# A change to a kernel

A Trainium2 kernel in Tile. Each change is traced through the code before it is run; then its result is given, and at the end why.

## The inputs

From the reference program:

~~~python
D_MODEL = 1024
BATCH = 1
SEQ = 1024
DEPTH = 1
CHUNK = 64
HEAD_DIM = 64
MIX_WIDTH = D_MODEL
A_HEADS = (MIX_WIDTH // 2) // HEAD_DIM
A_KV_HEADS = 2
A_GROUP = A_HEADS // A_KV_HEADS
A_WINDOW = 128
A_BAND_CHUNKS = -(-A_WINDOW // CHUNK) + 1
B_HEADS = (MIX_WIDTH - A_HEADS * HEAD_DIM) // HEAD_DIM
B_LEFT_CHUNKS = 8
B_BAND_CHUNKS = B_LEFT_CHUNKS + 1
B_MAX_REL = 128
D_FF = 4 * D_MODEL
EPS = 1e-6
NEG_INF = -1e30
QA_W = A_HEADS * HEAD_DIM
KA_W = A_KV_HEADS * HEAD_DIM
QB_W = B_HEADS * HEAD_DIM
PROJ_W = QA_W + 2 * KA_W + 3 * QB_W
kernel_name = "hybrid_swa_sink_chunk_relpos_block"
_drawn_inputs = setup_inputs
def setup_inputs(seed: int = 0) -> dict:
    key = jax.random.key(seed)
    ks = jax.random.split(key, 13)
    f32 = jnp.float32
    def nrm(k, shape, scale):
        return jax.random.normal(k, shape, f32) * scale
    return {
        "x": nrm(ks[0], (BATCH, SEQ, D_MODEL), 1.0),
        "norm1_g": 1.0 + nrm(ks[1], (DEPTH, D_MODEL), 0.02),
        "w_in": nrm(ks[2], (DEPTH, D_MODEL, PROJ_W), D_MODEL ** -0.5),
        "sinks_a": nrm(ks[3], (DEPTH, A_HEADS), 0.5),
        "rel_bias_b": nrm(ks[4], (DEPTH, B_HEADS, 2 * B_MAX_REL + 1), 0.1),
        "out_norm_a_g": 1.0 + nrm(ks[5], (DEPTH, QA_W), 0.02),
        "out_norm_b_g": 1.0 + nrm(ks[6], (DEPTH, QB_W), 0.02),
        "w_out": nrm(ks[7], (DEPTH, MIX_WIDTH, D_MODEL), MIX_WIDTH ** -0.5),
        "norm2_g": 1.0 + nrm(ks[8], (DEPTH, D_MODEL), 0.02),
        "w_ff1": nrm(ks[9], (DEPTH, D_MODEL, D_FF), D_MODEL ** -0.5),
        "w_ff2": nrm(ks[10], (DEPTH, D_FF, D_MODEL), D_FF ** -0.5),
        "final_norm_g": 1.0 + nrm(ks[11], (D_MODEL,), 0.02),
    }
def setup_inputs(seed=0):
    import zlib
    import numpy as np
    out = dict(_drawn_inputs(seed))
    spreads = {}
    factors = {'out_norm_a_g': 5.267, 'out_norm_b_g': 5.081, 'norm2_g': 3.961, 'final_norm_g': 2.823}
    for name, (base, spread) in spreads.items():
        noise = np.random.default_rng([zlib.crc32(name.encode()), seed]).standard_normal(out[name].shape)
        drawn = base * np.exp(spread * noise) if base else spread * noise
        out[name] = __import__('jax').numpy.asarray(drawn.astype(out[name].dtype))
    for name, factor in factors.items():
        out[name] = (out[name] * factor).astype(out[name].dtype)
    return out
~~~

## The kernel

This version passes the check below.

~~~python
from contextlib import ExitStack
import concourse.bass as bass
import concourse.tile as tile
from concourse import mybir
from concourse._compat import with_exitstack
from concourse.masks import make_identity
F32 = mybir.dt.float32
F32R = mybir.dt.float32r
AF = mybir.ActivationFunctionType
ALU = mybir.AluOpType
PSUM = bass.MemoryType.PSUM
DRAM = bass.MemoryType.DRAM
P = 128
SEQ = 1024
D = 1024
NK = D // P
TB = SEQ // P
HALF = 512
DFF = 4096
NF = DFF // P
HD = 64
EPS = 1e-6
NEG = -1e30
BIG = 3e38
QA0, KA0, VA0, QB0, KB0, VB0 = 0, 512, 640, 768, 1280, 1792
NPAGES = 18
FG = 2
@with_exitstack
def kernel_body(
    ctx: ExitStack,
    tc: tile.TileContext,
    x: bass.AP,
    norm1_g: bass.AP,
    w_in: bass.AP,
    sinks: bass.AP,
    relb: bass.AP,
    dist: bass.AP,
    og: bass.AP,
    w_out: bass.AP,
    norm2_g: bass.AP,
    w_ff1: bass.AP,
    w_ff2: bass.AP,
    final_g: bass.AP,
    out: bass.AP,
):
    nc = tc.nc
    cp = ctx.enter_context(tc.tile_pool(name="cp", bufs=1))
    main = ctx.enter_context(tc.tile_pool(name="main", bufs=1))
    small = ctx.enter_context(tc.tile_pool(name="small", bufs=4))
    dp = ctx.enter_context(tc.tile_pool(name="dp", bufs=1, space=DRAM))
    def f(ap):
        return ap.bitcast(F32)
    def page(shape, name, dt=F32R):
        return main.tile(shape, dt, tag="pg", bufs=NPAGES, name=name)
    def stage(shape, name):
        return main.tile(shape, F32, tag="ws", bufs=2, name=name)
    ident = cp.tile([P, P], F32, name="ident")
    make_identity(nc, ident)
    ones = cp.tile([P, 1], F32, name="ones")
    nc.vector.memset(ones, 1.0)
    eps4 = cp.tile([P, 1], F32, name="eps4")
    nc.vector.memset(eps4, EPS / 4)
    nsink = cp.tile([P, 8], F32, name="nsink")
    psink = cp.tile([P, 8], F32, name="psink")
    ogc = cp.tile([P, 8], F32, name="ogc")
    def split_l(engine, lo, full, hi):
        engine.tensor_tensor(lo, full, f(hi), ALU.subtract)
    def rstd(ss, n, width, name):
        r = small.tile([P, width], F32, tag=f"rs{width}", name=f"r_{name}")
        u = small.tile([P, width], F32, tag=f"ru{width}", name=f"u_{name}")
        w = small.tile([P, width], F32, tag=f"rw{width}", name=f"w_{name}")
        q = small.tile([P, width], F32, tag=f"rq{width}", name=f"q_{name}")
        nc.scalar.activation(u, ss, AF.Sqrt, bias=eps4, scale=1.0 / (4 * n))
        nc.vector.tensor_scalar(w, ss, 1.0 / (4 * n), EPS / 4, ALU.mult, ALU.add)
        nc.vector.reciprocal(q, u)
        nc.vector.tensor_tensor(w, w, q, ALU.mult)
        nc.vector.tensor_tensor(w, w, u, ALU.add)
        nc.vector.reciprocal(r, w)
        return r
    def mm3(ps, a, b, start, stop):
        nc.tensor.matmul(ps, a[0], b[0], start=start, stop=False)
        nc.tensor.matmul(ps, a[0], b[1], start=False, stop=False)
        nc.tensor.matmul(ps, a[1], b[0], start=False, stop=stop)
    def load_weight(src, shape, name, low_engine):
        st = stage(shape, f"st_{name}")
        nc.sync.dma_start(st, src)
        w = page([P, 2] + list(shape[1:]), f"w_{name}")
        nc.scalar.activation(w[:, 0], st, AF.Copy)
        split_l(low_engine, w[:, 1], st, w[:, 0])
        return w
    def norm_transpose(src, r, gb, dst_h, dst_l, cols, psum, psum_tag, psum_bufs, tmp, name):
        nc.vector.scalar_tensor_tensor(tmp, src, r, gb, ALU.mult, ALU.mult)
        for g in range(2):
            tp = psum.tile([P, 4, P], F32, tag=psum_tag, bufs=psum_bufs, name=f"tp_{name}_{g}")
            for k in range(4):
                nc.tensor.transpose(tp[:, k, :], tmp[:, (4 * g + k) * P : (4 * g + k + 1) * P], ident)
            nc.scalar.activation(dst_h[g][:, :, cols], tp, AF.Copy)
            split_l(nc.vector, dst_l[g][:, :, cols], tp, dst_h[g][:, :, cols])
    def act_pages(name):
        return [[[page([P, 4, HALF], f"{name}_{t}{hl}{g}") for g in range(2)] for hl in range(2)] for t in range(2)]
    yd = dp.tile([8, P, SEQ], F32, name="yd")
    ap_ = ExitStack()
    at = ap_.enter_context(tc.tile_pool(name="at", bufs=1))
    aps = ap_.enter_context(tc.tile_pool(name="aps", bufs=1, space=PSUM))
    g1b = page([P, D], "g1b", F32)
    nc.scalar.dma_start(g1b, norm1_g.partition_broadcast(P))
    nT = []
    for tb in range(TB):
        xn = page([P, 2, D], f"xn{tb}", F32)
        nc.sync.dma_start(xn[:, 0], x[tb * P : (tb + 1) * P, :])
        ss = small.tile([P, 1], F32, tag="ss", name=f"ss1_{tb}")
        nc.scalar.activation(xn[:, 1], xn[:, 0], AF.Square, accum_out=ss)
        r = rstd(ss, D, 1, f"n1_{tb}")
        t, c = tb // 4, slice((tb % 4) * P, (tb % 4 + 1) * P)
        if tb % 4 == 0:
            nT.append([[page([P, 4, HALF], f"nT{t}{hl}{g}") for g in range(2)] for hl in range(2)])
        norm_transpose(xn[:, 0], r, g1b, nT[t][0], nT[t][1], c, aps, "T", 2, xn[:, 1], f"n1_{tb}")
        if tb == 0:
            nc.scalar.dma_start(psink, sinks.partition_broadcast(P))
            nc.scalar.dma_start(ogc, og)
            nc.vector.tensor_scalar(nsink, psink, -1.0, None, ALU.mult)
    dbase = at.tile([P, 2 * P], F32, name="dbase")
    nc.scalar.dma_start(dbase, dist)
    padF = [at.tile([P, 2, 2 * P], F32R, name=f"padF{i}") for i in range(2)]
    padL = [at.tile([P, 2, 2 * P], F32R, name=f"padL{i}") for i in range(2)]
    for i in range(2):
        nc.gpsimd.memset(f(padF[i][:, :, P:]), 0.0)
        nc.gpsimd.memset(f(padL[i][:, :, :P]), 0.0)
    pad_count = [0, 0]
    def in_proj(c0, kind, name, dst, low_engine):
        w = load_weight(w_in[:, c0 : c0 + P].rearrange("(k p) c -> p k c", p=P), [P, NK, P], name, low_engine)
        for t in range(2):
            ps = aps.tile([P, HALF], F32, tag="in", bufs=1, name=f"ip_{name}_{t}")
            for k in range(NK):
                n = [nT[t][hl][k // 4][:, k % 4, :] for hl in range(2)]
                mm3(ps, (w[:, 0, k, :], w[:, 1, k, :]), n, k == 0, k == NK - 1)
            st = at.tile([P, 2, HALF], F32R, tag="tst", bufs=2, name=f"ts_{name}_{t}")
            c = slice(t * HALF, (t + 1) * HALF)
            if kind == "v":
                nc.scalar.activation(f(st[:, 0]), ps, AF.Copy)
                tp = aps.tile([P, 4, 2, HD], F32, tag="T", bufs=2, name=f"vt_{name}_{t}")
                for b in range(4):
                    nc.tensor.transpose(tp[:, b].rearrange("p a c -> p (a c)"), f(st[:, 0, b * P : (b + 1) * P]), ident)
                hi = dst[:, 4 * t : 4 * t + 4, :, :HD]
                nc.scalar.activation(hi, tp, AF.Copy)
                split_l(nc.vector, dst[:, 4 * t : 4 * t + 4, :, HD:], tp, hi)
                continue
            if kind == "q":
                nc.scalar.activation(st[:, 0], ps, AF.Copy, scale=HD**-0.5)
                nc.vector.scalar_tensor_tensor(st[:, 1], ps, HD**-0.5, f(st[:, 0]), ALU.mult, ALU.subtract)
                for s in range(2):
                    for hl in range(2):
                        nc.sync.dma_start(f(dst[hl * HD : (hl + 1) * HD, s, c]), f(st[s * HD : (s + 1) * HD, hl]))
            else:
                nc.scalar.activation(st[:, 0], ps, AF.Copy)
                split_l(nc.vector, st[:, 1], ps, st[:, 0])
                for s in range(2):
                    for rep in range(2):
                        nc.sync.dma_start(f(dst[s][rep * HD : (rep + 1) * HD, :, c]), f(st[s * HD : (s + 1) * HD]))
    def new_q(name):
        return page([P, 2, SEQ], f"Q{name}")
    def new_k(name):
        return [page([P, 2, SEQ], f"K{name}{s}") for s in range(2)]
    def new_v(name):
        return page([P, TB, 2, 2 * HD], f"V{name}")
    def softmax_block(kind, i, Q, K, bias, h, name):
        back = 1 if kind == "A" else 4
        nb = min(i, back) + 1
        k0 = i - nb + 1
        n = nb * P
        S = aps.tile([P, 2, 512], F32, tag="S", bufs=2, name=f"S_{name}")
        if n > 512:
            parts = [(S[:, 0, :320], 0, 320), (S[:, 1, :320], 320, 320)]
        else:
            w = max(n, 2 * P)
            parts = [(S[:, 0, :w], 0, w)]
        for hl in range(2):
            for dst, o, w in parts:
                nc.tensor.matmul(
                    dst, Q[:, i * P : (i + 1) * P], K[:, hl, k0 * P + o : k0 * P + o + w],
                    start=hl == 0, stop=hl == 1,
                )
        pr = at.tile([P, 5 * P], F32, tag="P", bufs=4, name=f"P_{name}")
        nm = small.tile([P, 1], F32, tag="nm", name=f"nm_{name}")
        bs = bias[:, (back + 1 - nb) * P : (back + 1) * P]
        init = nsink[:, h : h + 1] if kind == "A" else BIG
        if n > 512:
            v = lambda a: a.rearrange("p (a b) -> p a b", a=2)
            nc.vector.tensor_tensor_reduce(v(pr[:, :n]), S[:, :, :320], v(bs), -1.0, init, ALU.add, ALU.min, nm)
        else:
            nc.vector.tensor_tensor_reduce(pr[:, :n], S[:, 0, :n], bs, -1.0, init, ALU.add, ALU.min, nm)
        sm = small.tile([P, 1], F32, tag="sm", name=f"sm_{name}")
        nc.scalar.activation(pr[:, :n], pr[:, :n], AF.Exp, bias=nm, scale=-1.0, accum_out=sm)
        if kind == "A":
            es = small.tile([P, 1], F32, tag="es", name=f"es_{name}")
            nc.scalar.activation(es, psink[:, h : h + 1], AF.Exp, bias=nm)
            nc.vector.tensor_tensor(sm, sm, es, ALU.add)
        rs = small.tile([P, 1], F32, tag="rc", name=f"rc_{name}")
        nc.vector.reciprocal(rs, sm)
        nc.gpsimd.tensor_scalar(pr[:, :n], pr[:, :n], rs, None, ALU.mult)
        return k0, pr
    def attend(kind, h, t, Q, K, V, bias, Y, row):
        back = 1 if kind == "A" else 4
        name = f"{kind}{h}_{t}"
        i0 = 4 * t
        pr = {i: softmax_block(kind, i, Q, K, bias, h, f"{name}_{i}") for i in range(i0, i0 + 4)}
        units = []
        for kb in range(max(0, i0 - back), i0 + 4):
            qs = range(max(kb, i0), min(kb + back, i0 + 3) + 1)
            if kind == "A" and len(qs) == 2 and units and len(units[-1]) == 1 and len(units[-1][0][1]) == 2:
                units[-1].append((kb, qs))
            else:
                units.append([(kb, qs)])
        av = aps.tile([P, HALF], F32, tag="av", bufs=1, name=f"av_{name}")
        first = True
        for u, unit in enumerate(units):
            tp = aps.tile([P, HALF], F32, tag="T", bufs=2, name=f"pt_{name}_{u}")
            col = 0
            spans = []
            for kb, qs in unit:
                lo = col
                for i in qs:
                    k0, pt = pr[i]
                    nc.tensor.transpose(tp[:, col : col + P], pt[:, (kb - k0) * P : (kb - k0 + 1) * P], ident)
                    col += P
                spans.append((kb, qs, lo, col))
            if col == P:
                kb, qs = unit[0]
                front = qs[0] == i0
                pads = padF if front else padL
                T = pads[pad_count[front] % 2]
                pad_count[front] += 1
                o = 0 if front else P
                c0 = 0 if front else HALF - 2 * P
                runs = [(kb, 0, 2 * P, c0)]
            else:
                T = at.tile([P, 2, HALF], F32R, tag="PT", bufs=2, name=f"T_{name}_{u}")
                o = 0
                runs = [(kb, lo, hi, (qs[0] - i0) * P) for kb, qs, lo, hi in spans]
            nc.scalar.activation(T[:, 0, o : o + col], tp[:, :col], AF.Copy)
            split_l(nc.vector, T[:, 1, o : o + col], tp[:, :col], T[:, 0, o : o + col])
            for kb, lo, hi, c0 in runs:
                for hl in range(2):
                    nc.tensor.matmul(
                        av[:, c0 : c0 + hi - lo], V[:, kb, :], T[:, hl, lo:hi],
                        start=first, stop=unit is units[-1] and hl == 1, skip_group_check=True,
                    )
                    first = False
        co = at.tile([P, HALF], F32, tag="co", bufs=1, name=f"co_{name}")
        nc.scalar.activation(co[HD:], av[HD:], AF.Copy)
        nc.vector.tensor_tensor(Y[row : row + HD, :], av[:HD, :], co[HD:], ALU.add)
    sq = {}
    tails = {}
    def attend_pair(kind, j, Q, Ks, Vs, spill):
        m = j if kind == "A" else 4 + j
        biases = []
        for s in range(2):
            h = 2 * j + s
            b = at.tile([P, 5 * P], F32, tag="bias", bufs=2, name=f"b_{kind}{h}")
            if kind == "A":
                nc.gpsimd.tensor_scalar(b[:, : 2 * P], dbase, 2.0 ** -(h + 1), None, ALU.mult)
            else:
                nc.sync.dma_start(b, relb[h])
                nc.gpsimd.memset(b[:HD, 5 * P - HD :], NEG)
                nc.gpsimd.memset(b[HD:, :HD], NEG)
            biases.append(b)
        if j == 0:
            sq[kind] = at.tile([P, SEQ], F32, tag="sq", bufs=1, name=f"sq{kind}")
        ys = []
        for t in range(2):
            Y = at.tile([P, HALF], F32, tag="Y", bufs=2, name=f"Y{m}_{t}")
            for s in range(2):
                attend(kind, 2 * j + s, t, Q[:, s], Ks[s], Vs[s], biases[s], Y, s * HD)
            acc = sq[kind][:, t * HALF : (t + 1) * HALF]
            if j == 0:
                nc.gpsimd.tensor_tensor(acc, Y, Y, ALU.mult)
            else:
                tmp = at.tile([P, HALF], F32, tag="sqt", bufs=1, name=f"sqt{m}_{t}")
                nc.gpsimd.tensor_tensor(tmp, Y, Y, ALU.mult)
                nc.gpsimd.tensor_tensor(acc, acc, tmp, ALU.add)
            nc.sync.dma_start(yd[m, :, t * HALF : (t + 1) * HALF], Y)
    def group_rstd(kind):
        ps = aps.tile([P, TB], F32, tag="in", bufs=1, name=f"ss_{kind}")
        for tb in range(TB):
            nc.tensor.matmul(ps[:, tb : tb + 1], sq[kind][:, tb * P : (tb + 1) * P], ones, start=True, stop=True)
        return rstd(ps, HALF, TB, f"g{kind}")
    dve, pool = nc.vector, nc.gpsimd
    KA, VA, Q = new_k("A"), new_v("A"), new_q("A0")
    in_proj(KA0, "k", "kA", KA, dve)
    in_proj(QA0, "q", "qA0", Q, dve)
    in_proj(VA0, "v", "vA", VA, pool)
    for j in range(4):
        s = j // 2
        attend_pair("A", j, Q, [KA[s], KA[s]], [VA[:, :, s, :]] * 2, True)
        if j < 3:
            Q = new_q(f"A{j + 1}")
            in_proj(QA0 + (j + 1) * P, "q", f"qA{j + 1}", Q, pool)
        else:
            Q, K, V = new_q("B0"), new_k("B0"), new_v("B0")
            in_proj(KB0, "k", "kB0", K, pool)
            in_proj(QB0, "q", "qB0", Q, pool)
            in_proj(VB0, "v", "vB0", V, pool)
    rA = group_rstd("A")
    for j in range(4):
        attend_pair("B", j, Q, K, [V[:, :, s, :] for s in range(2)], True)
        if j < 3:
            b = j + 1
            Q, K, V = new_q(f"B{b}"), new_k(f"B{b}"), new_v(f"B{b}")
            in_proj(KB0 + b * P, "k", f"kB{b}", K, pool)
            in_proj(QB0 + b * P, "q", f"qB{b}", Q, pool)
            in_proj(VB0 + b * P, "v", f"vB{b}", V, pool)
    rB = group_rstd("B")
    ap_.close()
    mp = ctx.enter_context(tc.tile_pool(name="mp", bufs=1))
    mps = ctx.enter_context(tc.tile_pool(name="mps", bufs=1, space=PSUM))
    g2b = mp.tile([P, D], F32, name="g2b")
    nc.scalar.dma_start(g2b, norm2_g.partition_broadcast(P))
    gfb = mp.tile([P, D], F32, name="gfb")
    nc.scalar.dma_start(gfb, final_g.partition_broadcast(P))
    hres = [page([P, 2, D], f"h{i}", F32) for i in range(4)]
    for tb in range(TB):
        nc.sync.dma_start(hres[tb // 2][:, tb % 2], x[tb * P : (tb + 1) * P, :])
    def load_y(m):
        st = stage([P, SEQ], f"sty{m}")
        nc.sync.dma_start(st, yd[m])
        y = page([P, 2, SEQ], f"y{m}")
        nc.scalar.activation(y[:, 0], st, AF.Copy, scale=ogc[:, m : m + 1])
        nc.vector.scalar_tensor_tensor(y[:, 1], st, ogc[:, m : m + 1], f(y[:, 0]), ALU.mult, ALU.subtract)
        return y
    n2T = []
    def norm2(tb):
        h = hres[tb // 2][:, tb % 2]
        tmp = mp.tile([P, D], F32, tag="n2", bufs=1, name=f"n2_{tb}")
        ss = small.tile([P, 1], F32, tag="ss", name=f"ss2_{tb}")
        nc.scalar.activation(tmp, h, AF.Square, accum_out=ss)
        r = rstd(ss, D, 1, f"n2_{tb}")
        t, c = tb // 4, slice((tb % 4) * P, (tb % 4 + 1) * P)
        if tb % 4 == 0:
            n2T.append([[page([P, 4, HALF], f"n2T{t}{hl}{g}") for g in range(2)] for hl in range(2)])
        norm_transpose(h, r, g2b, n2T[t][0], n2T[t][1], c, mps, "mm", 4, tmp, f"n2_{tb}")
    for grp, rr in ((0, rA), (1, rB)):
        ys, ws = [], []
        for m in range(4 * grp, 4 * grp + 4):
            ys.append(load_y(m))
            ws.append(load_weight(w_out[m * P : (m + 1) * P, :], [P, D], f"o{m}", pool))
        for tb in range(TB):
            h = hres[tb // 2][:, tb % 2]
            for dh in range(2):
                c = slice(dh * HALF, (dh + 1) * HALF)
                ps = mps.tile([P, HALF], F32, tag="mm", bufs=4, name=f"op_{grp}_{tb}_{dh}")
                for q in range(4):
                    y, w = ys[q], ws[q]
                    mm3(
                        ps, [y[:, hl, tb * P : (tb + 1) * P] for hl in range(2)], [w[:, hl, c] for hl in range(2)],
                        q == 0, q == 3,
                    )
                nc.vector.scalar_tensor_tensor(h[:, c], ps, rr[:, tb : tb + 1], h[:, c], ALU.mult, ALU.add)
            if grp == 1:
                norm2(tb)
    def ff1(fi):
        w = load_weight(w_ff1[:, fi * P : (fi + 1) * P].rearrange("(k p) c -> p k c", p=P), [P, NK, P], f"f1_{fi}", pool)
        u = page([P, 2, SEQ], f"u{fi}")
        for t in range(2):
            ps = mps.tile([P, HALF], F32, tag="mm", bufs=4, name=f"f1_{fi}_{t}")
            for k in range(NK):
                n = [n2T[t][hl][k // 4][:, k % 4, :] for hl in range(2)]
                mm3(ps, (w[:, 0, k, :], w[:, 1, k, :]), n, k == 0, k == NK - 1)
            c = slice(t * HALF, (t + 1) * HALF)
            rl = mp.tile([P, HALF], F32, tag="rl", bufs=2, name=f"rl_{fi}_{t}")
            nc.scalar.activation(rl, ps, AF.Relu)
            uf = mp.tile([P, HALF], F32, tag="uf", bufs=2, name=f"uf_{fi}_{t}")
            nc.vector.scalar_tensor_tensor(uf, ps, 0.0, rl, ALU.max, ALU.mult)
            nc.scalar.activation(u[:, 0, c], uf, AF.Copy)
            split_l(nc.vector, u[:, 1, c], uf, u[:, 0, c])
        return u
    def finish(tb):
        h = hres[tb // 2][:, tb % 2]
        tmp = mp.tile([P, D], F32, tag="n2", bufs=1, name=f"fo_{tb}")
        ss = small.tile([P, 1], F32, tag="ss", name=f"ssf_{tb}")
        nc.scalar.activation(tmp, h, AF.Square, accum_out=ss)
        r = rstd(ss, D, 1, f"nf_{tb}")
        nc.vector.scalar_tensor_tensor(tmp, h, r, gfb, ALU.mult, ALU.mult)
        nc.sync.dma_start(out[tb * P : (tb + 1) * P, :], tmp)
    for g in range(NF // FG):
        us, ws = [], []
        for fi in range(g * FG, (g + 1) * FG):
            us.append(ff1(fi))
            ws.append(load_weight(w_ff2[fi * P : (fi + 1) * P, :], [P, D], f"f2_{fi}", pool))
        for tb in range(TB):
            h = hres[tb // 2][:, tb % 2]
            ps = mps.tile([P, 2, HALF], F32, tag="f2", bufs=2, name=f"f2_{g}_{tb}")
            for dh in range(2):
                c = slice(dh * HALF, (dh + 1) * HALF)
                for q in range(FG):
                    u, w = us[q], ws[q]
                    mm3(
                        ps[:, dh], [u[:, hl, tb * P : (tb + 1) * P] for hl in range(2)], [w[:, hl, c] for hl in range(2)],
                        q == 0, q == FG - 1,
                    )
            nc.vector.tensor_tensor(h, ps.rearrange("p a b -> p (a b)"), h, ALU.add)
            if g == NF // FG - 1:
                finish(tb)
_INS = [
    "x", "norm1_g", "w_in", "sinks_a", "relb", "dist", "og", "w_out", "norm2_g", "w_ff1", "w_ff2", "final_norm_g",
]
def _lay_out(inputs):
    import numpy as np
    a = {n: np.ascontiguousarray(v) for n, v in inputs.items()}
    rel = a["rel_bias_b"][0]
    far = np.repeat(rel[:, 256:], 512, axis=1)
    ext = np.concatenate([far, rel[:, 255:0:-1]], axis=1)
    band = np.stack([ext[:, 127 - p : 127 - p + 640] for p in range(128)], axis=1)
    d = -np.abs(128 + np.arange(128)[:, None] - np.arange(256)[None, :]).astype(np.float32)
    d[:64, 192:] = NEG
    d[64:, :64] = NEG
    og = np.concatenate([a["out_norm_a_g"][0], a["out_norm_b_g"][0]]).reshape(8, 128).T
    lay = {
        "x": a["x"][0], "norm1_g": a["norm1_g"][0], "w_in": a["w_in"][0], "sinks_a": a["sinks_a"][0],
        "relb": band, "dist": d, "og": og, "w_out": a["w_out"][0], "norm2_g": a["norm2_g"][0],
        "w_ff1": a["w_ff1"][0], "w_ff2": a["w_ff2"][0], "final_norm_g": a["final_norm_g"],
    }
    return {n: np.ascontiguousarray(lay[n]) for n in _INS}
def build(arrays):
    import concourse.bacc as _bacc
    nc = _bacc.Bacc("TRN2", target_bir_lowering=False, num_devices=1)
    args = [nc.dram_tensor(f"in_{n}_dram", arrays[n].shape, F32, kind="ExternalInput").ap() for n in _INS]
    args.append(nc.dram_tensor("out_0_dram", (SEQ, D), F32, kind="ExternalOutput").ap())
    with tile.TileContext(nc) as tc:
        kernel_body(tc, *args)
    return nc
def kernel(**inputs):
    from concourse.bass_utils import run_bass_kernel_spmd as _run
    arrays = _lay_out(inputs)
    nc = build(arrays)
    r = _run(nc, [{f"in_{n}_dram": v for n, v in arrays.items()}], core_ids=[0])
    return r.results[0]["out_0_dram"].reshape(1, SEQ, D)
~~~

## The check

Each version is built for the chip and then run in the instruction-level simulator with its race detector on. The run must end, and the outputs must be finite and agree with the reference within bounds. A version can fail by a data race, a semaphore race, a deadlock, NaN or inf, wrong values, a read of memory that it has not written, or a refusal by the build. The simulator fills memory that was never written with NaN and refuses most reads of bytes that still belong to an earlier tile. Tile gives a tile its slot at its first write; tiles of one tag take their slots in the order in which the code first writes them, while other ready work may be reordered; a deadlock over slots is found when the kernel is built. The race detector takes semaphore waits and drains, with what follows from them, as order. Queue order serves between TensorE's matmuls and transposes, except in the row-tile case below; on another engine it does not order a compute instruction's write after an earlier compute instruction's read, whatever the distance. It also counts as data races, when nothing orders them, two engines on one PSUM bank and 32-partition quadrant, reads included; two matmuls from different row tiles of one tiling mode into one bank and quadrant; and two Pool instructions in which different Q7 cores both read or both write the same 16 partitions, the cores being counted from each operand's start partition. A wait on an engine's compute instruction covers its earlier compute instructions. Most reads of SBUF or PSUM bytes last written under another tensor's name are refused, padding included.

## Change 1, to the kernel above

~~~diff
--- before.py
+++ after.py
@@ -23,13 +23,14 @@
 NEG = -1e30
 BIG = 3e38
 QA0, KA0, VA0, QB0, KB0, VB0 = 0, 512, 640, 768, 1280, 1792
-NPAGES = 18
+NPAGES = 17
 FG = 2
 @with_exitstack
 def kernel_body(
     ctx: ExitStack,
     tc: tile.TileContext,
     x: bass.AP,
+    xT: bass.AP,
     norm1_g: bass.AP,
     w_in: bass.AP,
     sinks: bass.AP,
@@ -53,7 +54,7 @@
     def page(shape, name, dt=F32R):
         return main.tile(shape, dt, tag="pg", bufs=NPAGES, name=name)
     def stage(shape, name):
-        return main.tile(shape, F32, tag="ws", bufs=2, name=name)
+        return main.tile(shape, F32, tag="ws", bufs=3, name=name)
     ident = cp.tile([P, P], F32, name="ident")
     make_identity(nc, ident)
     ones = cp.tile([P, 1], F32, name="ones")
@@ -63,10 +64,16 @@
     nsink = cp.tile([P, 8], F32, name="nsink")
     psink = cp.tile([P, 8], F32, name="psink")
     ogc = cp.tile([P, 8], F32, name="ogc")
+    g1c = cp.tile([P, 8], F32, name="g1c")
+    nc.scalar.dma_start(g1c, norm1_g)
+    nc.scalar.dma_start(ogc, og)
+    nc.scalar.dma_start(psink, sinks.partition_broadcast(P))
+    nc.vector.tensor_scalar(nsink, psink, -1.0, None, ALU.mult)
     def split_l(engine, lo, full, hi):
         engine.tensor_tensor(lo, full, f(hi), ALU.subtract)
-    def rstd(ss, n, width, name):
-        r = small.tile([P, width], F32, tag=f"rs{width}", name=f"r_{name}")
+    def rstd(ss, n, width, name, r=None):
+        if r is None:
+            r = small.tile([P, width], F32, tag=f"rs{width}", name=f"r_{name}")
         u = small.tile([P, width], F32, tag=f"ru{width}", name=f"u_{name}")
         w = small.tile([P, width], F32, tag=f"rw{width}", name=f"w_{name}")
         q = small.tile([P, width], F32, tag=f"rq{width}", name=f"q_{name}")
@@ -88,37 +95,36 @@
         nc.scalar.activation(w[:, 0], st, AF.Copy)
         split_l(low_engine, w[:, 1], st, w[:, 0])
         return w
-    def norm_transpose(src, r, gb, dst_h, dst_l, cols, psum, psum_tag, psum_bufs, tmp, name):
-        nc.vector.scalar_tensor_tensor(tmp, src, r, gb, ALU.mult, ALU.mult)
-        for g in range(2):
-            tp = psum.tile([P, 4, P], F32, tag=psum_tag, bufs=psum_bufs, name=f"tp_{name}_{g}")
-            for k in range(4):
-                nc.tensor.transpose(tp[:, k, :], tmp[:, (4 * g + k) * P : (4 * g + k + 1) * P], ident)
-            nc.scalar.activation(dst_h[g][:, :, cols], tp, AF.Copy)
-            split_l(nc.vector, dst_l[g][:, :, cols], tp, dst_h[g][:, :, cols])
-    def act_pages(name):
-        return [[[page([P, 4, HALF], f"{name}_{t}{hl}{g}") for g in range(2)] for hl in range(2)] for t in range(2)]
     yd = dp.tile([8, P, SEQ], F32, name="yd")
     ap_ = ExitStack()
     at = ap_.enter_context(tc.tile_pool(name="at", bufs=1))
     aps = ap_.enter_context(tc.tile_pool(name="aps", bufs=1, space=PSUM))
-    g1b = page([P, D], "g1b", F32)
-    nc.scalar.dma_start(g1b, norm1_g.partition_broadcast(P))
-    nT = []
-    for tb in range(TB):
-        xn = page([P, 2, D], f"xn{tb}", F32)
-        nc.sync.dma_start(xn[:, 0], x[tb * P : (tb + 1) * P, :])
-        ss = small.tile([P, 1], F32, tag="ss", name=f"ss1_{tb}")
-        nc.scalar.activation(xn[:, 1], xn[:, 0], AF.Square, accum_out=ss)
-        r = rstd(ss, D, 1, f"n1_{tb}")
-        t, c = tb // 4, slice((tb % 4) * P, (tb % 4 + 1) * P)
-        if tb % 4 == 0:
-            nT.append([[page([P, 4, HALF], f"nT{t}{hl}{g}") for g in range(2)] for hl in range(2)])
-        norm_transpose(xn[:, 0], r, g1b, nT[t][0], nT[t][1], c, aps, "T", 2, xn[:, 1], f"n1_{tb}")
-        if tb == 0:
-            nc.scalar.dma_start(psink, sinks.partition_broadcast(P))
-            nc.scalar.dma_start(ogc, og)
-            nc.vector.tensor_scalar(nsink, psink, -1.0, None, ALU.mult)
+    r1 = cp.tile([P, TB], F32, name="r1")
+    R1 = at.tile([P, SEQ], F32, name="R1")
+    xT_src = xT.rearrange("(k p) s -> p k s", p=P)
+    nT = [[[page([P, 4, HALF], f"nT{t}{hl}{g}") for g in range(2)] for hl in range(2)] for t in range(2)]
+    def load_xT(t, g):
+        xs = page([P, 4, HALF], f"xs{t}{g}", F32)
+        for k in range(4):
+            nc.sync.dma_start(xs[:, k], xT_src[:, 4 * g + k, t * HALF : (t + 1) * HALF])
+        for k in range(4):
+            gain = g1c[:, 4 * g + k : 4 * g + k + 1]
+            hi = nT[t][0][g][:, k]
+            nc.scalar.activation(hi, xs[:, k], AF.Copy, scale=gain)
+            nc.vector.scalar_tensor_tensor(nT[t][1][g][:, k], xs[:, k], gain, f(hi), ALU.mult, ALU.subtract)
+    def token_scales(t):
+        ss = small.tile([P, 4], F32, tag="ss4", name=f"ss1_{t}")
+        for b in range(4):
+            tb = 4 * t + b
+            xs = stage([P, D], f"xr{tb}")
+            nc.sync.dma_start(xs, x[tb * P : (tb + 1) * P, :])
+            nc.scalar.activation(xs, xs, AF.Square, accum_out=ss[:, b : b + 1])
+        c = slice(4 * t, 4 * t + 4)
+        rstd(ss, D, 4, f"n1_{t}", r1[:, c])
+        tp = aps.tile([P, HALF], F32, tag="T", bufs=2, name=f"r1_{t}")
+        for b in range(4):
+            nc.tensor.transpose(tp[:, b * P : (b + 1) * P], r1[:, 4 * t + b : 4 * t + b + 1].to_broadcast([P, P]), ident)
+        nc.scalar.activation(R1[:, t * HALF : (t + 1) * HALF], tp, AF.Copy)
     dbase = at.tile([P, 2 * P], F32, name="dbase")
     nc.scalar.dma_start(dbase, dist)
     padF = [at.tile([P, 2, 2 * P], F32R, name=f"padF{i}") for i in range(2)]
@@ -127,48 +133,54 @@
         nc.gpsimd.memset(f(padF[i][:, :, P:]), 0.0)
         nc.gpsimd.memset(f(padL[i][:, :, :P]), 0.0)
     pad_count = [0, 0]
-    def in_proj(c0, kind, name, dst, low_engine):
-        w = load_weight(w_in[:, c0 : c0 + P].rearrange("(k p) c -> p k c", p=P), [P, NK, P], name, low_engine)
-        for t in range(2):
-            ps = aps.tile([P, HALF], F32, tag="in", bufs=1, name=f"ip_{name}_{t}")
+    def in_proj(c0, kind, name, dst, low_engine, halves=(0, 1), w=None, ps=None):
+        if w is None:
+            w = proj_weight(c0, name, low_engine)
+        for t in halves:
+            acc = aps.tile([P, HALF], F32, tag="in", bufs=1, name=f"ip_{name}_{t}") if ps is None else ps[:, t]
             for k in range(NK):
                 n = [nT[t][hl][k // 4][:, k % 4, :] for hl in range(2)]
-                mm3(ps, (w[:, 0, k, :], w[:, 1, k, :]), n, k == 0, k == NK - 1)
+                mm3(acc, (w[:, 0, k, :], w[:, 1, k, :]), n, k == 0, k == NK - 1)
             st = at.tile([P, 2, HALF], F32R, tag="tst", bufs=2, name=f"ts_{name}_{t}")
             c = slice(t * HALF, (t + 1) * HALF)
             if kind == "v":
-                nc.scalar.activation(f(st[:, 0]), ps, AF.Copy)
+                nc.scalar.activation(f(st[:, 0]), acc, AF.Copy)
                 tp = aps.tile([P, 4, 2, HD], F32, tag="T", bufs=2, name=f"vt_{name}_{t}")
                 for b in range(4):
                     nc.tensor.transpose(tp[:, b].rearrange("p a c -> p (a c)"), f(st[:, 0, b * P : (b + 1) * P]), ident)
-                hi = dst[:, 4 * t : 4 * t + 4, :, :HD]
-                nc.scalar.activation(hi, tp, AF.Copy)
-                split_l(nc.vector, dst[:, 4 * t : 4 * t + 4, :, HD:], tp, hi)
+                for b in range(4):
+                    tb = 4 * t + b
+                    r = r1[:, tb : tb + 1]
+                    hi = dst[:, tb, :, :HD]
+                    nc.scalar.activation(hi, tp[:, b], AF.Copy, scale=r)
+                    nc.vector.scalar_tensor_tensor(dst[:, tb, :, HD:], tp[:, b], r, f(hi), ALU.mult, ALU.subtract)
                 continue
             if kind == "q":
-                nc.scalar.activation(st[:, 0], ps, AF.Copy, scale=HD**-0.5)
-                nc.vector.scalar_tensor_tensor(st[:, 1], ps, HD**-0.5, f(st[:, 0]), ALU.mult, ALU.subtract)
-                for s in range(2):
+                nc.vector.scalar_tensor_tensor(f(st[:, 1]), acc, HD**-0.5, R1[:, c], ALU.mult, ALU.mult)
+            else:
+                nc.vector.tensor_tensor(f(st[:, 1]), acc, R1[:, c], ALU.mult)
+            nc.scalar.activation(st[:, 0], f(st[:, 1]), AF.Copy)
+            split_l(nc.gpsimd, st[:, 1], f(st[:, 1]), st[:, 0])
+            for s in range(2):
+                if kind == "q":
                     for hl in range(2):
                         nc.sync.dma_start(f(dst[hl * HD : (hl + 1) * HD, s, c]), f(st[s * HD : (s + 1) * HD, hl]))
-            else:
-                nc.scalar.activation(st[:, 0], ps, AF.Copy)
-                split_l(nc.vector, st[:, 1], ps, st[:, 0])
-                for s in range(2):
+                else:
                     for rep in range(2):
                         nc.sync.dma_start(f(dst[s][rep * HD : (rep + 1) * HD, :, c]), f(st[s * HD : (s + 1) * HD]))
+    def proj_weight(c0, name, low_engine):
+        return load_weight(w_in[:, c0 : c0 + P].rearrange("(k p) c -> p k c", p=P), [P, NK, P], name, low_engine)
     def new_q(name):
         return page([P, 2, SEQ], f"Q{name}")
     def new_k(name):
         return [page([P, 2, SEQ], f"K{name}{s}") for s in range(2)]
     def new_v(name):
         return page([P, TB, 2, 2 * HD], f"V{name}")
-    def softmax_block(kind, i, Q, K, bias, h, name):
+    def scores(kind, i, Q, K, bias, h, S, pr, nm, sm):
         back = 1 if kind == "A" else 4
         nb = min(i, back) + 1
         k0 = i - nb + 1
         n = nb * P
-        S = aps.tile([P, 2, 512], F32, tag="S", bufs=2, name=f"S_{name}")
         if n > 512:
             parts = [(S[:, 0, :320], 0, 320), (S[:, 1, :320], 320, 320)]
         else:
@@ -180,8 +192,6 @@
                     dst, Q[:, i * P : (i + 1) * P], K[:, hl, k0 * P + o : k0 * P + o + w],
                     start=hl == 0, stop=hl == 1,
                 )
-        pr = at.tile([P, 5 * P], F32, tag="P", bufs=4, name=f"P_{name}")
-        nm = small.tile([P, 1], F32, tag="nm", name=f"nm_{name}")
         bs = bias[:, (back + 1 - nb) * P : (back + 1) * P]
         init = nsink[:, h : h + 1] if kind == "A" else BIG
         if n > 512:
@@ -189,21 +199,40 @@
             nc.vector.tensor_tensor_reduce(v(pr[:, :n]), S[:, :, :320], v(bs), -1.0, init, ALU.add, ALU.min, nm)
         else:
             nc.vector.tensor_tensor_reduce(pr[:, :n], S[:, 0, :n], bs, -1.0, init, ALU.add, ALU.min, nm)
-        sm = small.tile([P, 1], F32, tag="sm", name=f"sm_{name}")
         nc.scalar.activation(pr[:, :n], pr[:, :n], AF.Exp, bias=nm, scale=-1.0, accum_out=sm)
+        return k0, n, pr
+    def softmax_group(kind, i0, Q, K, bias, h, name):
+        nm = small.tile([P, 4], F32, tag="nm", name=f"nm_{name}")
+        sm = small.tile([P, 4], F32, tag="sm", name=f"sm_{name}")
+        rc = small.tile([P, 4], F32, tag="rc", name=f"rc_{name}")
+        pr = {}
+        def normalise(i):
+            k0, n, p = pr[i]
+            nc.vector.tensor_scalar(p[:, :n], p[:, :n], rc[:, i - i0 : i - i0 + 1], None, ALU.mult)
+        for b in range(4):
+            one = slice(b, b + 1)
+            if kind == "B" or b % 2 == 0:
+                S = aps.tile([P, 2, 512], F32, tag="S", bufs=2, name=f"S_{name}_{b}")
+                pt = at.tile([P, 5 * P], F32, tag="P", bufs=4, name=f"P_{name}_{b}")
+            Sb = S if kind == "B" else S[:, b % 2 : b % 2 + 1]
+            pb = pt if kind == "B" else pt[:, b % 2 * 2 * P : (b % 2 + 1) * 2 * P]
+            pr[i0 + b] = scores(kind, i0 + b, Q, K, bias, h, Sb, pb, nm[:, one], sm[:, one])
+            if kind == "B":
+                nc.vector.reciprocal(rc[:, one], sm[:, one])
+                normalise(i0 + b)
         if kind == "A":
-            es = small.tile([P, 1], F32, tag="es", name=f"es_{name}")
-            nc.scalar.activation(es, psink[:, h : h + 1], AF.Exp, bias=nm)
+            es = small.tile([P, 4], F32, tag="es", name=f"es_{name}")
+            nc.scalar.activation(es, nm, AF.Exp, bias=psink[:, h : h + 1])
             nc.vector.tensor_tensor(sm, sm, es, ALU.add)
-        rs = small.tile([P, 1], F32, tag="rc", name=f"rc_{name}")
-        nc.vector.reciprocal(rs, sm)
-        nc.gpsimd.tensor_scalar(pr[:, :n], pr[:, :n], rs, None, ALU.mult)
-        return k0, pr
+            nc.vector.reciprocal(rc, sm)
+            for b in range(4):
+                normalise(i0 + b)
+        return pr
     def attend(kind, h, t, Q, K, V, bias, Y, row):
         back = 1 if kind == "A" else 4
         name = f"{kind}{h}_{t}"
         i0 = 4 * t
-        pr = {i: softmax_block(kind, i, Q, K, bias, h, f"{name}_{i}") for i in range(i0, i0 + 4)}
+        pr = softmax_group(kind, i0, Q, K, bias, h, name)
         units = []
         for kb in range(max(0, i0 - back), i0 + 4):
             qs = range(max(kb, i0), min(kb + back, i0 + 3) + 1)
@@ -220,7 +249,7 @@
             for kb, qs in unit:
                 lo = col
                 for i in qs:
-                    k0, pt = pr[i]
+                    k0, _, pt = pr[i]
                     nc.tensor.transpose(tp[:, col : col + P], pt[:, (kb - k0) * P : (kb - k0 + 1) * P], ident)
                     col += P
                 spans.append((kb, qs, lo, col))
@@ -251,7 +280,7 @@
         nc.vector.tensor_tensor(Y[row : row + HD, :], av[:HD, :], co[HD:], ALU.add)
     sq = {}
     tails = {}
-    def attend_pair(kind, j, Q, Ks, Vs, spill):
+    def attend_pair(kind, j, Q, Ks, Vs, y=None):
         m = j if kind == "A" else 4 + j
         biases = []
         for s in range(2):
@@ -266,7 +295,6 @@
             biases.append(b)
         if j == 0:
             sq[kind] = at.tile([P, SEQ], F32, tag="sq", bufs=1, name=f"sq{kind}")
-        ys = []
         for t in range(2):
             Y = at.tile([P, HALF], F32, tag="Y", bufs=2, name=f"Y{m}_{t}")
             for s in range(2):
@@ -278,7 +306,15 @@
                 tmp = at.tile([P, HALF], F32, tag="sqt", bufs=1, name=f"sqt{m}_{t}")
                 nc.gpsimd.tensor_tensor(tmp, Y, Y, ALU.mult)
                 nc.gpsimd.tensor_tensor(acc, acc, tmp, ALU.add)
-            nc.sync.dma_start(yd[m, :, t * HALF : (t + 1) * HALF], Y)
+            c = slice(t * HALF, (t + 1) * HALF)
+            if y is None:
+                nc.sync.dma_start(yd[m, :, c], Y)
+            else:
+                split_y(y, c, Y, m)
+    def split_y(y, c, src, m):
+        gain = ogc[:, m : m + 1]
+        nc.scalar.activation(y[:, 0, c], src, AF.Copy, scale=gain)
+        nc.vector.scalar_tensor_tensor(y[:, 1, c], src, gain, f(y[:, 0, c]), ALU.mult, ALU.subtract)
     def group_rstd(kind):
         ps = aps.tile([P, TB], F32, tag="in", bufs=1, name=f"ss_{kind}")
         for tb in range(TB):
@@ -286,12 +322,22 @@
         return rstd(ps, HALF, TB, f"g{kind}")
     dve, pool = nc.vector, nc.gpsimd
     KA, VA, Q = new_k("A"), new_v("A"), new_q("A0")
-    in_proj(KA0, "k", "kA", KA, dve)
-    in_proj(QA0, "q", "qA0", Q, dve)
-    in_proj(VA0, "v", "vA", VA, pool)
+    first = [("k", KA0, "kA", KA), ("q", QA0, "qA0", Q), ("v", VA0, "vA", VA)]
+    wts = [proj_weight(KA0, "kA", dve)]
+    load_xT(0, 0)
+    load_xT(0, 1)
+    wts += [proj_weight(QA0, "qA0", pool), proj_weight(VA0, "vA", pool)]
+    token_scales(0)
+    load_xT(1, 0)
+    load_xT(1, 1)
+    token_scales(1)
+    psq = [aps.tile([P, 2, HALF], F32, tag="S", bufs=2, name=f"ip_first{i}") for i in range(2)] + [None]
+    for t in range(2):
+        for (kind, c0, name, dst), w, ps in zip(first, wts, psq):
+            in_proj(c0, kind, name, dst, None, (t,), w, ps)
     for j in range(4):
         s = j // 2
-        attend_pair("A", j, Q, [KA[s], KA[s]], [VA[:, :, s, :]] * 2, True)
+        attend_pair("A", j, Q, [KA[s], KA[s]], [VA[:, :, s, :]] * 2)
         if j < 3:
             Q = new_q(f"A{j + 1}")
             in_proj(QA0 + (j + 1) * P, "q", f"qA{j + 1}", Q, pool)
@@ -301,62 +347,81 @@
             in_proj(QB0, "q", "qB0", Q, pool)
             in_proj(VB0, "v", "vB0", V, pool)
     rA = group_rstd("A")
+    def load_y(m):
+        st = stage([P, SEQ], f"sty{m}")
+        nc.sync.dma_start(st, yd[m])
+        y = page([P, 2, SEQ], f"y{m}")
+        split_y(y, slice(0, SEQ), st, m)
+        return y
+    def out_weight(m):
+        return load_weight(w_out[m * P : (m + 1) * P, :], [P, D], f"o{m}", pool)
+    hres = []
+    def out_proj(ys, ws, rr, tb, dh, psum, tag, bufs, name):
+        c = slice(dh * HALF, (dh + 1) * HALF)
+        h = hres[tb // 2][:, tb % 2, c]
+        ps = psum.tile([P, HALF], F32, tag=tag, bufs=bufs, name=f"op_{name}_{tb}_{dh}")
+        for q, (y, w) in enumerate(zip(ys, ws)):
+            mm3(
+                ps, [y[:, hl, tb * P : (tb + 1) * P] for hl in range(2)], [w[:, hl, c] for hl in range(2)],
+                q == 0, q == 3,
+            )
+        nc.vector.scalar_tensor_tensor(h, ps, rr[:, tb : tb + 1], h, ALU.mult, ALU.add)
+    y7 = None
     for j in range(4):
-        attend_pair("B", j, Q, K, [V[:, :, s, :] for s in range(2)], True)
+        if j == 3:
+            y7 = page([P, 2, SEQ], "y7")
+        attend_pair("B", j, Q, K, [V[:, :, s, :] for s in range(2)], y7)
         if j < 3:
             b = j + 1
             Q, K, V = new_q(f"B{b}"), new_k(f"B{b}"), new_v(f"B{b}")
             in_proj(KB0 + b * P, "k", f"kB{b}", K, pool)
             in_proj(QB0 + b * P, "q", f"qB{b}", Q, pool)
             in_proj(VB0 + b * P, "v", f"vB{b}", V, pool)
+        else:
+            ys, ws = [], []
+            for m in range(4):
+                ys.append(load_y(m))
+                ws.append(out_weight(m))
+            for tb in range(TB):
+                if tb % 2 == 0:
+                    hres.append(page([P, 2, D], f"h{tb // 2}", F32))
+                nc.sync.dma_start(hres[tb // 2][:, tb % 2], x[tb * P : (tb + 1) * P, :])
+                for dh in range(2):
+                    out_proj(ys, ws, rA, tb, dh, aps, "in", 1, "A")
     rB = group_rstd("B")
     ap_.close()
-    mp = ctx.enter_context(tc.tile_pool(name="mp", bufs=1))
-    mps = ctx.enter_context(tc.tile_pool(name="mps", bufs=1, space=PSUM))
-    g2b = mp.tile([P, D], F32, name="g2b")
-    nc.scalar.dma_start(g2b, norm2_g.partition_broadcast(P))
-    gfb = mp.tile([P, D], F32, name="gfb")
-    nc.scalar.dma_start(gfb, final_g.partition_broadcast(P))
-    hres = [page([P, 2, D], f"h{i}", F32) for i in range(4)]
-    for tb in range(TB):
-        nc.sync.dma_start(hres[tb // 2][:, tb % 2], x[tb * P : (tb + 1) * P, :])
-    def load_y(m):
-        st = stage([P, SEQ], f"sty{m}")
-        nc.sync.dma_start(st, yd[m])
-        y = page([P, 2, SEQ], f"y{m}")
-        nc.scalar.activation(y[:, 0], st, AF.Copy, scale=ogc[:, m : m + 1])
-        nc.vector.scalar_tensor_tensor(y[:, 1], st, ogc[:, m : m + 1], f(y[:, 0]), ALU.mult, ALU.subtract)
-        return y
+    mp = ctx.enter_context(tc.tile_pool(name="mp", bufs=1, reuse_waits="tile"))
+    mps = ctx.enter_context(tc.tile_pool(name="mps", bufs=1, space=PSUM, reuse_waits="tile"))
+    g2b = mp.tile([P, D], F32, tag="gb", name="g2b")
+    nc.sync.dma_start(g2b, norm2_g.partition_broadcast(P))
+    r2 = cp.tile([P, TB], F32, name="r2")
     n2T = []
     def norm2(tb):
         h = hres[tb // 2][:, tb % 2]
-        tmp = mp.tile([P, D], F32, tag="n2", bufs=1, name=f"n2_{tb}")
-        ss = small.tile([P, 1], F32, tag="ss", name=f"ss2_{tb}")
-        nc.scalar.activation(tmp, h, AF.Square, accum_out=ss)
-        r = rstd(ss, D, 1, f"n2_{tb}")
+        tmp = mp.tile([P, D], F32, tag="n2", bufs=2, name=f"n2_{tb}")
+        nc.vector.tensor_tensor(tmp, h, g2b, ALU.mult)
         t, c = tb // 4, slice((tb % 4) * P, (tb % 4 + 1) * P)
         if tb % 4 == 0:
             n2T.append([[page([P, 4, HALF], f"n2T{t}{hl}{g}") for g in range(2)] for hl in range(2)])
-        norm_transpose(h, r, g2b, n2T[t][0], n2T[t][1], c, mps, "mm", 4, tmp, f"n2_{tb}")
-    for grp, rr in ((0, rA), (1, rB)):
-        ys, ws = [], []
-        for m in range(4 * grp, 4 * grp + 4):
-            ys.append(load_y(m))
-            ws.append(load_weight(w_out[m * P : (m + 1) * P, :], [P, D], f"o{m}", pool))
-        for tb in range(TB):
-            h = hres[tb // 2][:, tb % 2]
-            for dh in range(2):
-                c = slice(dh * HALF, (dh + 1) * HALF)
-                ps = mps.tile([P, HALF], F32, tag="mm", bufs=4, name=f"op_{grp}_{tb}_{dh}")
-                for q in range(4):
-                    y, w = ys[q], ws[q]
-                    mm3(
-                        ps, [y[:, hl, tb * P : (tb + 1) * P] for hl in range(2)], [w[:, hl, c] for hl in range(2)],
-                        q == 0, q == 3,
-                    )
-                nc.vector.scalar_tensor_tensor(h[:, c], ps, rr[:, tb : tb + 1], h[:, c], ALU.mult, ALU.add)
-            if grp == 1:
-                norm2(tb)
+        for g in range(2):
+            tp = mps.tile([P, 4, P], F32, tag="mm", bufs=4, name=f"tp_{tb}_{g}")
+            for k in range(4):
+                nc.tensor.transpose(tp[:, k, :], tmp[:, (4 * g + k) * P : (4 * g + k + 1) * P], ident)
+            nc.scalar.activation(n2T[t][0][g][:, :, c], tp, AF.Copy)
+            split_l(nc.vector, n2T[t][1][g][:, :, c], tp, n2T[t][0][g][:, :, c])
+        ss = small.tile([P, 1], F32, tag="ss", name=f"ss2_{tb}")
+        junk = mp.tile([P, D], F32, tag="n2", bufs=2, name=f"jk_{tb}")
+        nc.scalar.activation(junk, h, AF.Square, accum_out=ss)
+        nc.vector.tensor_scalar(ss, ss, 1.0 / D, EPS, ALU.mult, ALU.add)
+        nc.vector.reciprocal(r2[:, tb : tb + 1], ss)
+    ys, ws = [], []
+    for m in range(4, 8):
+        ys.append(load_y(m) if m < 7 else y7)
+        ws.append(out_weight(m))
+    for tb in range(TB):
+        for dh in range(2):
+            out_proj(ys, ws, rB, tb, dh, mps, "mm", 4, "B")
+        norm2(tb)
     def ff1(fi):
         w = load_weight(w_ff1[:, fi * P : (fi + 1) * P].rearrange("(k p) c -> p k c", p=P), [P, NK, P], f"f1_{fi}", pool)
         u = page([P, 2, SEQ], f"u{fi}")
@@ -366,42 +431,63 @@
                 n = [n2T[t][hl][k // 4][:, k % 4, :] for hl in range(2)]
                 mm3(ps, (w[:, 0, k, :], w[:, 1, k, :]), n, k == 0, k == NK - 1)
             c = slice(t * HALF, (t + 1) * HALF)
-            rl = mp.tile([P, HALF], F32, tag="rl", bufs=2, name=f"rl_{fi}_{t}")
+            rl = mp.tile([P, HALF], F32, tag="rl", bufs=3, name=f"rl_{fi}_{t}")
             nc.scalar.activation(rl, ps, AF.Relu)
-            uf = mp.tile([P, HALF], F32, tag="uf", bufs=2, name=f"uf_{fi}_{t}")
-            nc.vector.scalar_tensor_tensor(uf, ps, 0.0, rl, ALU.max, ALU.mult)
-            nc.scalar.activation(u[:, 0, c], uf, AF.Copy)
-            split_l(nc.vector, u[:, 1, c], uf, u[:, 0, c])
+            nc.vector.scalar_tensor_tensor(rl, ps, 0.0, rl, ALU.max, ALU.mult)
+            nc.scalar.activation(u[:, 0, c], rl, AF.Copy)
+            split_l(nc.vector, u[:, 1, c], rl, u[:, 0, c])
         return u
-    def finish(tb):
-        h = hres[tb // 2][:, tb % 2]
-        tmp = mp.tile([P, D], F32, tag="n2", bufs=1, name=f"fo_{tb}")
-        ss = small.tile([P, 1], F32, tag="ss", name=f"ssf_{tb}")
-        nc.scalar.activation(tmp, h, AF.Square, accum_out=ss)
-        r = rstd(ss, D, 1, f"nf_{tb}")
-        nc.vector.scalar_tensor_tensor(tmp, h, r, gfb, ALU.mult, ALU.mult)
-        nc.sync.dma_start(out[tb * P : (tb + 1) * P, :], tmp)
-    for g in range(NF // FG):
-        us, ws = [], []
-        for fi in range(g * FG, (g + 1) * FG):
-            us.append(ff1(fi))
-            ws.append(load_weight(w_ff2[fi * P : (fi + 1) * P, :], [P, D], f"f2_{fi}", pool))
+    def w2(fi):
+        st = stage([P, D], f"st_f2_{fi}")
+        nc.sync.dma_start(st, w_ff2[fi * P : (fi + 1) * P, :])
+        w = mp.tile([P, 2, D], F32R, tag="w2", bufs=4, name=f"w_f2_{fi}")
+        nc.scalar.activation(w[:, 0], st, AF.Copy)
+        split_l(pool, w[:, 1], st, w[:, 0])
+        return w
+    gfb = []
+    def ff2(us, ws, last):
+        n = len(us)
         for tb in range(TB):
             h = hres[tb // 2][:, tb % 2]
-            ps = mps.tile([P, 2, HALF], F32, tag="f2", bufs=2, name=f"f2_{g}_{tb}")
+            r = r2[:, tb : tb + 1]
+            name = f"{tb}_{last}"
+            ps = mps.tile([P, 2, HALF], F32, tag="f2", bufs=2, name=f"f2_{name}")
             for dh in range(2):
                 c = slice(dh * HALF, (dh + 1) * HALF)
-                for q in range(FG):
-                    u, w = us[q], ws[q]
+                for q, (u, w) in enumerate(zip(us, ws)):
                     mm3(
                         ps[:, dh], [u[:, hl, tb * P : (tb + 1) * P] for hl in range(2)], [w[:, hl, c] for hl in range(2)],
-                        q == 0, q == FG - 1,
+                        q == 0, q == n - 1,
                     )
-            nc.vector.tensor_tensor(h, ps.rearrange("p a b -> p (a b)"), h, ALU.add)
-            if g == NF // FG - 1:
-                finish(tb)
+            if not last:
+                nc.vector.scalar_tensor_tensor(h, ps.rearrange("p a b -> p (a b)"), r, h, ALU.mult, ALU.add)
+                continue
+            ss = small.tile([P, 2], F32, tag="ssf", name=f"ssf_{tb}")
+            tmp = mp.tile([P, D], F32, tag="n2", bufs=2, name=f"fo_{tb}")
+            for dh in range(2):
+                c = slice(dh * HALF, (dh + 1) * HALF)
+                nc.vector.scalar_tensor_tensor(h[:, c], ps[:, dh], r, h[:, c], ALU.mult, ALU.add)
+                nc.scalar.activation(tmp[:, c], h[:, c], AF.Square, accum_out=ss[:, dh : dh + 1])
+            nc.vector.tensor_tensor(ss[:, :1], ss[:, :1], ss[:, 1:], ALU.add)
+            rf = rstd(ss[:, :1], D, 1, f"nf_{tb}")
+            for dh in range(2):
+                c = slice(dh * HALF, (dh + 1) * HALF)
+                nc.vector.scalar_tensor_tensor(tmp[:, c], h[:, c], rf, gfb[0][:, c], ALU.mult, ALU.mult)
+                nc.sync.dma_start(out[tb * P : (tb + 1) * P, c], tmp[:, c])
+    groups = [range(g, g + FG) for g in range(0, NF - 4, FG)] + [range(NF - 4, NF)]
+    pending = None
+    for g in groups:
+        us = [ff1(fi) for fi in g]
+        ws = [w2(fi) for fi in g]
+        if pending:
+            ff2(*pending, False)
+        pending = (us, ws)
+        if g is groups[0]:
+            gfb.append(mp.tile([P, D], F32, tag="gb", name="gfb"))
+            nc.sync.dma_start(gfb[0], final_g.partition_broadcast(P))
+    ff2(*pending, True)
 _INS = [
-    "x", "norm1_g", "w_in", "sinks_a", "relb", "dist", "og", "w_out", "norm2_g", "w_ff1", "w_ff2", "final_norm_g",
+    "x", "xT", "norm1_g", "w_in", "sinks_a", "relb", "dist", "og", "w_out", "norm2_g", "w_ff1", "w_ff2", "final_norm_g",
 ]
 def _lay_out(inputs):
     import numpy as np
@@ -415,7 +501,7 @@
     d[64:, :64] = NEG
     og = np.concatenate([a["out_norm_a_g"][0], a["out_norm_b_g"][0]]).reshape(8, 128).T
     lay = {
-        "x": a["x"][0], "norm1_g": a["norm1_g"][0], "w_in": a["w_in"][0], "sinks_a": a["sinks_a"][0],
+        "x": a["x"][0], "xT": a["x"][0].T, "norm1_g": a["norm1_g"][0].reshape(8, 128).T, "w_in": a["w_in"][0], "sinks_a": a["sinks_a"][0],
         "relb": band, "dist": d, "og": og, "w_out": a["w_out"][0], "norm2_g": a["norm2_g"][0],
         "w_ff1": a["w_ff1"][0], "w_ff2": a["w_ff2"][0], "final_norm_g": a["final_norm_g"],
     }
@@ -425,7 +511,7 @@
     nc = _bacc.Bacc("TRN2", target_bir_lowering=False, num_devices=1)
     args = [nc.dram_tensor(f"in_{n}_dram", arrays[n].shape, F32, kind="ExternalInput").ap() for n in _INS]
     args.append(nc.dram_tensor("out_0_dram", (SEQ, D), F32, kind="ExternalOutput").ap())
-    with tile.TileContext(nc) as tc:
+    with tile.TileContext(nc, schedule_with_timeline_sim=True) as tc:
         kernel_body(tc, *args)
     return nc
 def kernel(**inputs):
~~~

### Trace

1. The diff in order.
 - `NPAGES` goes from 18 to 17. Stage tag `ws` goes from 2 to 3 bufs. `xT` is added.
 - `g1c` is new; the `ogc` and `psink` loads and the `nsink` computation move earlier. `rstd` accepts an `r`.
 - The norm1 transposes go. `load_xT` builds `nT` from `xT`; `token_scales` fills `r1` and `R1` through tag `T`.
 - `in_proj` takes halves, weights and a PSUM tile, and scales by `R1` or `r1`.
 - Softmax works in groups; kind A puts two blocks in one `S` and one `P` tile.
 - `y7` is written directly; `out_proj` for A runs in `aps`, tag `in`.
 - `mp` and `mps` get `reuse_waits="tile"`. `norm2` defers its scale to `r2`.
 - The feed-forward loop delays `ff2` by one group. Tag `w2` has 4 bufs, `n2` 2, `rl` 3, and `gb` is shared.
 - The scheduler flag is set.

2. Is there SBUF space? A page is 2·1024·4 = 8192 bytes, so 17 take 139264. Stages take 3·4096 = 12288. `at` holds `R1` 4096, `dbase` 1024, pads 8192, `tst` 8192, `P` 10240, `PT` 8192, `co` 2048, `bias` 5120, `sq` 4096, `Y` 4096 and `sqt` 2048, which is 57344. The sum is 208896, the same as before: one page less, one stage and `R1` more. `cp` holds 512 + 8·32 = 768. `small` has 18 tags of 4·32 bytes, 2304. The total is 211968, against about 208 KiB. It fits, with about 900 bytes left. Later, `mp` holds 4096 + 8192 + 6144 + 32768 = 51200, under the 57344 that `at` gave up.

3. PSUM: `aps` has `T` 2, `in` 1, `S` 2·2 and `av` 1, which is 8 banks. `mps` has `mm` 4 and `f2` 2·2, also 8. The Trainium skill gives 8 banks per partition, so both are full and legal.

4. New operands. `split_l(nc.gpsimd, st[:, 1], f(st[:, 1]), st[:, 0])` touches only SBUF, so Pool's ban on PSUM is respected. It overwrites `st[:, 1]` element by element after the copy that reads it, and Tile tracks both. Normalising moves to VectorE on SBUF. `tensor_tensor(f(st[:, 1]), acc, R1[:, c])` has one PSUM input, which is allowed.

5. Are the new names written before being read? `g1c` comes from its DMA. `r1[:, c]` is written by `rstd(..., r1[:, c])` before the transposes and before the V scaling. `R1` halves are written by both `token_scales` calls, ahead of the first `in_proj`. In `_lay_out`, `norm1_g` becomes `reshape(8, 128).T`, so column 4g+k matches that slab of `xT`. These reads are covered.

6. Do the softmax numbers hold? `nm` is min(−(S+bias), −sink), so exp(psink + nm) equals the old expression with bias and input exchanged. For A, block b uses bank b%2 of `S` and a 256-column half of `pt`; n is at most 256. Block 0 multiplies 256 columns of K and uses 128, as n = 128. Values agree.

7. Does deferring the norm2 scale hold? relu(r·a)² = r²·relu(a)², and `r2` is 1/(ss/1024 + EPS), which is r². `ff2` multiplies by it before adding h. The algebra closes.

8. Page slots by live count, in code order. At the start: 3 weights, 8 `nT`, 2 KA, Q and VA give 15; `xs` adds one earlier, at 12. A middle trip of B: 8 `nT`, 2 K, Q, V and one weight give 13. During A's `out_proj`: `y7`, 4 y, 4 w and 4 `hres` give 13. All stay under 17.

9. Group B's `out_proj` with `norm2`: `hres` 4, y4..y7 4, w4..w7 4. The write for tb=0 adds `n2T[0]`, 4 more: 16 held. None can go early: every trip tb reads all of `ys` and `ws`, `hres` lasts to the end, and `n2T[0]` lasts through `ff1`. So 1 slot is free when tb=4 asks for 4. Can the waiting writes be overtaken by the `out_proj` of tb=5..7, which would release 8 pages?

10. The limit is tag `mm`, 4 slots, shared by `op_*` and `tp_*` and first written in code order: tp_4_0, tp_4_1, op_5_0, op_5_1, tp_5_0, tp_5_1, op_6_0. At tb=4, `nc.scalar.activation(n2T[t][0][g][:, :, c], tp, AF.Copy)` with g=0 takes page 17. Then `split_l(nc.vector, n2T[t][1][g][:, :, c], tp, ...)` needs page 18 and stops. It reads tp_4_0, so that bank stays held. For g=1, both destination pages come later in order, so tp_4_1 stays held too.

11. Two `mm` slots remain. op_5_0 and op_5_1 pass through them and are freed by the add into h. Norm2(5) transposes into tp_5_0 and tp_5_1. The low split of tp_5_0 targets the same unplaced page, and tp_5_1 targets two unplaced pages. All 4 slots are now held. op_6_0 cannot be written, so w4..w7 and y4..y7 still have readers left, and no page comes free. The cycle is closed: split of tp_4_0 → page → `out_proj` of tb=6 → `mm` slot → split of tp_4_0.

12. Why does the same count not stop the earlier code? With 18 pages, two were free, so both g=0 pages were placed. tp_4_0, tp_5_0 and tp_6_0 drained, and only tp_4_1, tp_5_1 and tp_6_1 were held. One slot was left, enough for op_7_0 then op_7_1, after which the 8 pages were freed. The margin was exactly one `mm` slot, and the lost page removes it. Tag `n2` does not help: each `tmp` is free once its transposes finish.

13. The feed-forward end: 12 pages + 2 pending u + 4 u + a weight is 19, over 17. There `ff2` of the pending group uses only `f2`, and its `w2` tiles are already placed, so it can run ahead and free its u pages. That place does not lock. `gfb` waits for `g2b`'s last reader, all earlier.

14. What `reuse_waits="tile"` does is not printed; it is set on `mp` and `mps`, and cannot add a page to `main`. The slot cycle in steps 10 and 11 follows from the first-write order on any schedule, and the build meets it before anything runs. Forecast: a deadlock over tags `pg` and `mm`.

Verdict before the run: it deadlocks (chance of passing: 8 in 100).

### Result

The version deadlocked.

~~~text
DeadlockException: Deadlock detected!
Tile gfb_5118 (needed by I-5119, InstDMACopy from kernel.py::487) is waiting for a slot of tag 'gb' of pool 'mp' (bufs=1); all of that tag's slots are held by g2b_4538.
Tile st_f1_3_5186 (needed by I-5187, InstDMACopy from kernel.py::93) is waiting for a slot of tag 'ws' of pool 'main' (bufs=3); all of that tag's slots are held by st_f1_0_4976, st_f1_1_5042, st_f1_2_5120.
Tile n2T110_4808 (needed by I-4816, InstTensorTensor from kernel.py::73) is waiting for a slot of tag 'pg' of pool 'main' (bufs=17); all of that tag's slots are held by h0_4275, h1_4334, h2_4393, h3_4452, n2T000_4606, n2T001_4607, n2T010_4608, n2T011_4609, n2T100_4806, w_o4_4548, w_o5_4558, w_o6_4568, w_o7_4573, y4_4543, y5_4553, y6_4563, y7_3844.
Tile op_B_6_0_4878 (needed by I-4879, InstMatmult from kernel.py::88) is waiting for a slot of tag 'mm' of pool 'mps' (bufs=4); all of that tag's slots are held by tp_4_0_4810, tp_4_1_4817, tp_5_0_4859, tp_5_1_4866.
If the tiles on a line above must be live at the same time, raise bufs= for their tag or give some of them another tag.
  line 520, in kernel: nc = build(arrays)
  line 514, in build: with tile.TileContext(nc, schedule_with_timeline_sim=True) as tc:
~~~

## Trying a fix

Steps 9 to 11 found this fault. The message confirms them: `n2T110` waits for tag `pg`, whose 17 slots include `w_o4` to `w_o7`, while `op_B_6_0` waits for `mm`, held by `tp_4_0`, `tp_4_1`, `tp_5_0` and `tp_5_1`. The `gfb` and `st_f1_3` lines follow from this.

~~~diff
--- before.py
+++ after.py
@@ -415,8 +415,15 @@
         nc.vector.tensor_scalar(ss, ss, 1.0 / D, EPS, ALU.mult, ALU.add)
         nc.vector.reciprocal(r2[:, tb : tb + 1], ss)
+    def row_weight(src, name):
+        st = stage([P, D], f"st_{name}")
+        nc.sync.dma_start(st, src)
+        w = mp.tile([P, 2, D], F32R, tag="w2", bufs=4, name=f"w_{name}")
+        nc.scalar.activation(w[:, 0], st, AF.Copy)
+        split_l(pool, w[:, 1], st, w[:, 0])
+        return w
     ys, ws = [], []
     for m in range(4, 8):
         ys.append(load_y(m) if m < 7 else y7)
-        ws.append(out_weight(m))
+        ws.append(row_weight(w_out[m * P : (m + 1) * P, :], f"o{m}"))
     for tb in range(TB):
         for dh in range(2):
@@ -439,10 +446,5 @@
         return u
     def w2(fi):
-        st = stage([P, D], f"st_f2_{fi}")
-        nc.sync.dma_start(st, w_ff2[fi * P : (fi + 1) * P, :])
-        w = mp.tile([P, 2, D], F32R, tag="w2", bufs=4, name=f"w_f2_{fi}")
-        nc.scalar.activation(w[:, 0], st, AF.Copy)
-        split_l(pool, w[:, 1], st, w[:, 0])
-        return w
+        return row_weight(w_ff2[fi * P : (fi + 1) * P, :], f"f2_{fi}")
     gfb = []
     def ff2(us, ws, last):
~~~

The four group B weights move into tag `w2`, whose four 8192-byte slots stand idle until the feed-forward part. Pages then peak at 4 `hres` + 4 y + 8 `n2T` = 16 of 17, so every `mm` tile drains. Space is unchanged. `w_f2_0` now waits for the last group B `out_proj`, which needs neither stage nor `w2` slot. The remaining risks are the earlier reuse of `at` bytes under `reuse_waits="tile"` and a race or value fault that the deadlock hid. Neither is likely enough to outweigh the cure. Chance of passing: 83 in 100.

The patched version passed the check.

The pass confirms that moving the group B weights to tag `w2` breaks the cycle, and with it that steps 9 to 11 had the cause; the patched version was not run on a chip. It is a cure. Given up: those weights can no longer be placed before `mp` has its space. "Pages then peak at" 16 holds only for `norm2`: an ordinary trip of the feed-forward loop takes 12 + 2 + 2 + 1 = 17, and the last group asks for 19 in code order, as step 13 counts; it gets its pages as the pending `ff2` frees its two u pages.

## Why change 1 failed

The rule comes from the check's statement about Tile: tiles of one tag are first written in code order, so a tile that finds no slot also holds back every later tile of its tag. A cycle closes when the readers that would free the first tag need a slot of a second tag that the blocked work holds.

Before the change, two free pages let the g=0 low split of the second half go through, and one `mm` slot stayed open for the last projections.

On a chip. The build stops while the instructions are being ordered, so no program exists and nothing reaches a chip.

The trace in hindsight. The verdict before the run was right, and steps 9 to 11 decided it. The recount agrees with 211968 bytes, eight banks in each PSUM pool, 51200 bytes in `mp`, and the one-slot margin of step 12. Step 14 left `reuse_waits` open; the result shows that it did not prevent this cycle. The failing build did not get past step 13's feed-forward end. The patched version did, with the feed-forward page counts unchanged, and it passed.

To carry over. When a change removes a slot from a shared tag, or keeps more tiles of it live, count the live tiles at the point where a new set is first written while an older set still has readers. Then check whether those later readers need slots of another tag that the blocked work is holding.
